# Out-projection weight units (from `U_SPLIT` on) streamed in two half-unit DMAs, with matching load, split and matmul waits

A Trainium2 kernel in raw Bass, reviewed for correctness before it was run.

## The reference

~~~python
import math
import jax, jax.numpy as jnp
from jax import lax
import numpy as np
D_MODEL = 2048
BATCH = 1
SEQ = 512
DEPTH = 1
HEAD_DIM = D_MODEL // 16
A_HEADS = 6
A_KV_HEADS = 2
A_GROUP = A_HEADS // A_KV_HEADS
A_WINDOW = 128
B_HEADS = 6
B_PATTERNS = ((128, 1), (512, 4), (2048, 16))
M_HEADS = 4
MEM_LEN = 256
BLOCK = 128
REL_BUCKETS = 32
REL_MAX_EXACT = 16
REL_MAX_DISTANCE = 2048
D_FF = 5632
CONV_WIDTH = 3
EPS = 1e-6
NEG = -1e30
A_Q = A_HEADS * HEAD_DIM
A_KV = A_KV_HEADS * HEAD_DIM
B_W = B_HEADS * HEAD_DIM
M_W = M_HEADS * HEAD_DIM
MIX_WIDTH = A_Q + B_W + M_W
IN_COLS = A_Q + 2 * A_KV + 3 * B_W + M_W
REL_HEADS = A_HEADS + B_HEADS
kernel_name = "hybrid_swa_sink_dilated_mem_convffn"
def rms_norm(x, g):
    xf = x.astype(jnp.float32)
    y = xf * lax.rsqrt(jnp.mean(xf * xf, axis=-1, keepdims=True) + EPS)
    return (y * g.astype(jnp.float32)).astype(x.dtype)
def rel_bucket(dist):
    n = jnp.maximum(dist, 0)
    nf = jnp.maximum(n, 1).astype(jnp.float32)
    large = REL_MAX_EXACT + (jnp.log(nf / REL_MAX_EXACT)
                             / math.log(REL_MAX_DISTANCE / REL_MAX_EXACT)
                             * (REL_BUCKETS - REL_MAX_EXACT)).astype(jnp.int32)
    large = jnp.minimum(large, REL_BUCKETS - 1)
    return jnp.where(n < REL_MAX_EXACT, n, large)
def rel_bias_block(table, dilation, n_kv, n_group):
    rel = jnp.arange(BLOCK)[:, None] + BLOCK - jnp.arange(2 * BLOCK)[None, :]
    b = table[rel_bucket(rel * dilation)]
    return jnp.moveaxis(b, -1, 0).reshape(n_kv, n_group, BLOCK, 2 * BLOCK).astype(jnp.float32)
def banded_attention(q, k, v, bias, max_dist, sink=None):
    N, L, KV, G, Dh = q.shape
    nb = L // BLOCK
    qb = q.reshape(N, nb, BLOCK, KV, G, Dh)
    def two_blocks(t):
        tb = t.reshape(N, nb, BLOCK, KV, Dh)
        prev = jnp.pad(tb, ((0, 0), (1, 0), (0, 0), (0, 0), (0, 0)))[:, :-1]
        return jnp.concatenate([prev, tb], axis=2)
    kb, vb = two_blocks(k), two_blocks(v)
    s = jnp.einsum('nbqhgd,nbkhd->nbhgqk', qb, kb,
                   preferred_element_type=jnp.float32) * (Dh ** -0.5)
    rel = jnp.arange(BLOCK)[:, None] + BLOCK - jnp.arange(2 * BLOCK)[None, :]
    key_pos = jnp.arange(nb)[:, None] * BLOCK + jnp.arange(2 * BLOCK)[None, :] - BLOCK
    valid = ((rel >= 0) & (rel <= max_dist))[None] & (key_pos >= 0)[:, None, :]
    s = jnp.where(valid[None, :, None, None], s + bias[None, None], NEG)
    m = jnp.max(s, axis=-1)
    if sink is not None:
        sk = sink.astype(jnp.float32).reshape(KV, G)[None, None, :, :, None]
        m = jnp.maximum(m, sk)
    p = jnp.exp(s - m[..., None])
    den = jnp.sum(p, axis=-1)
    if sink is not None:
        den = den + jnp.exp(sk - m)
    o = jnp.einsum('nbhgqk,nbkhd->nbqhgd', p.astype(v.dtype), vb,
                   preferred_element_type=jnp.float32)
    o = o / jnp.transpose(den, (0, 1, 4, 2, 3))[..., None]
    lse = jnp.transpose(m + jnp.log(den), (0, 1, 4, 2, 3))
    return o.reshape(N, L, KV, G, Dh), lse.reshape(N, L, KV, G)
def mixer_a(q, k, v, sinks, bias_a):
    Bn, S = q.shape[:2]
    qg = q.reshape(Bn, S, A_KV_HEADS, A_GROUP, HEAD_DIM)
    o, _ = banded_attention(qg, k, v, bias_a, A_WINDOW - 1, sinks)
    return o.reshape(Bn, S, A_Q).astype(q.dtype)
def mixer_b(q, k, v, table_b):
    Bn, S = q.shape[:2]
    outs, lses = [], []
    for window, dil in B_PATTERNS:
        span = window // dil
        unit = dil * BLOCK
        S_pad = -(-S // unit) * unit
        M = S_pad // dil
        def by_class(t):
            t = jnp.pad(t, ((0, 0), (0, S_pad - S), (0, 0), (0, 0)))
            t = t.reshape(Bn, M, dil, B_HEADS, HEAD_DIM).transpose(0, 2, 1, 3, 4)
            return t.reshape(Bn * dil, M, B_HEADS, HEAD_DIM)
        qc, kc, vc = by_class(q), by_class(k), by_class(v)
        bias = rel_bias_block(table_b, dil, B_HEADS, 1)
        o, lse = banded_attention(qc[:, :, :, None], kc, vc, bias, span)
        o = o.reshape(Bn, dil, M, B_HEADS, HEAD_DIM).transpose(0, 2, 1, 3, 4)
        o = o.reshape(Bn, S_pad, B_HEADS, HEAD_DIM)[:, :S]
        lse = lse.reshape(Bn, dil, M, B_HEADS).transpose(0, 2, 1, 3).reshape(Bn, S_pad, B_HEADS)[:, :S]
        outs.append(o)
        lses.append(lse)
    w = jax.nn.softmax(jnp.stack(lses, axis=0), axis=0)
    o = jnp.sum(w[..., None] * jnp.stack(outs, axis=0), axis=0)
    return o.reshape(Bn, S, B_W).astype(q.dtype)
def mixer_mem(q, mk, mv):
    Bn, S = q.shape[:2]
    s = jnp.einsum('bshd,bmhd->bhsm', q, mk,
                   preferred_element_type=jnp.float32) * (HEAD_DIM ** -0.5)
    p = jax.nn.softmax(s, axis=-1)
    o = jnp.einsum('bhsm,bmhd->bshd', p.astype(mv.dtype), mv)
    return o.reshape(Bn, S, M_W)
def conv_glu_ffn(h, w_up, conv_w, conv_b, w_down):
    u = h @ w_up
    c = lax.conv_general_dilated(u, conv_w[:, None, :].astype(u.dtype), window_strides=(1,),
                                 padding=[(CONV_WIDTH - 1, 0)],
                                 dimension_numbers=('NWC', 'WIO', 'NWC'),
                                 feature_group_count=2 * D_FF) + conv_b
    gate, val = jnp.split(c, 2, axis=-1)
    return (jax.nn.gelu(gate, approximate=True) * val) @ w_down
def setup_inputs(seed: int = 0) -> dict:
    key = jax.random.key(seed)
    ks = jax.random.split(key, 20)
    f32 = jnp.float32
    def nrm(k, shape, scale):
        return jax.random.normal(k, shape, f32) * scale
    def gain(k, shape):
        return 1.0 + 0.05 * jax.random.normal(k, shape, f32)
    return {
        "x": nrm(ks[0], (BATCH, SEQ, D_MODEL), 1.0),
        "mem": nrm(ks[1], (BATCH, MEM_LEN, D_MODEL), 1.0),
        "rel_bias": nrm(ks[2], (REL_BUCKETS, REL_HEADS), 0.2),
        "g_mix_pre": gain(ks[3], (DEPTH, D_MODEL)),
        "w_in": nrm(ks[4], (DEPTH, D_MODEL, IN_COLS), D_MODEL ** -0.5),
        "a_sinks": nrm(ks[5], (DEPTH, A_HEADS), 0.5),
        "g_mem": gain(ks[6], (DEPTH, D_MODEL)),
        "w_mem_kv": nrm(ks[7], (DEPTH, D_MODEL, 2 * M_W), D_MODEL ** -0.5),
        "g_out": gain(ks[8], (DEPTH, MIX_WIDTH)),
        "w_out": nrm(ks[9], (DEPTH, MIX_WIDTH, D_MODEL), MIX_WIDTH ** -0.5),
        "g_mix_post": gain(ks[10], (DEPTH, D_MODEL)),
        "g_ffn_pre": gain(ks[11], (DEPTH, D_MODEL)),
        "w_up": nrm(ks[12], (DEPTH, D_MODEL, 2 * D_FF), D_MODEL ** -0.5),
        "conv_w": nrm(ks[13], (DEPTH, CONV_WIDTH, 2 * D_FF), CONV_WIDTH ** -0.5),
        "conv_b": nrm(ks[14], (DEPTH, 2 * D_FF), 0.01),
        "w_down": nrm(ks[15], (DEPTH, D_FF, D_MODEL), D_FF ** -0.5),
        "g_ffn_post": gain(ks[16], (DEPTH, D_MODEL)),
    }
def reference(x, mem, rel_bias, g_mix_pre, w_in, a_sinks, g_mem, w_mem_kv, g_out, w_out,
              g_mix_post, g_ffn_pre, w_up, conv_w, conv_b, w_down, g_ffn_post):
    Bn, S, _ = x.shape
    splits = [A_Q, A_Q + A_KV, A_Q + 2 * A_KV, A_Q + 2 * A_KV + B_W,
              A_Q + 2 * A_KV + 2 * B_W, A_Q + 2 * A_KV + 3 * B_W]
    bias_a = rel_bias_block(rel_bias[:, :A_HEADS], 1, A_KV_HEADS, A_GROUP)
    table_b = rel_bias[:, A_HEADS:]
    for l in range(DEPTH):
        h = rms_norm(x, g_mix_pre[l])
        proj = h @ w_in[l]
        qa, ka, va, qb, kb, vb, qm = jnp.split(proj, splits, axis=-1)
        qa = qa.reshape(Bn, S, A_HEADS, HEAD_DIM)
        ka = ka.reshape(Bn, S, A_KV_HEADS, HEAD_DIM)
        va = va.reshape(Bn, S, A_KV_HEADS, HEAD_DIM)
        qb = qb.reshape(Bn, S, B_HEADS, HEAD_DIM)
        kb = kb.reshape(Bn, S, B_HEADS, HEAD_DIM)
        vb = vb.reshape(Bn, S, B_HEADS, HEAD_DIM)
        qm = qm.reshape(Bn, S, M_HEADS, HEAD_DIM)
        mkv = rms_norm(mem, g_mem[l]) @ w_mem_kv[l]
        mk, mv = jnp.split(mkv, 2, axis=-1)
        mk = mk.reshape(Bn, MEM_LEN, M_HEADS, HEAD_DIM)
        mv = mv.reshape(Bn, MEM_LEN, M_HEADS, HEAD_DIM)
        oa = mixer_a(qa, ka, va, a_sinks[l], bias_a)
        ob = mixer_b(qb, kb, vb, table_b)
        om = mixer_mem(qm, mk, mv)
        y = jnp.concatenate([
            rms_norm(oa, g_out[l, :A_Q]),
            rms_norm(ob, g_out[l, A_Q:A_Q + B_W]),
            rms_norm(om, g_out[l, A_Q + B_W:]),
        ], axis=-1) @ w_out[l]
        x = x + rms_norm(y, g_mix_post[l])
        h = rms_norm(x, g_ffn_pre[l])
        f = conv_glu_ffn(h, w_up[l], conv_w[l], conv_b[l], w_down[l])
        x = x + rms_norm(f, g_ffn_post[l])
    return x
_drawn_inputs = setup_inputs
def setup_inputs(seed=0):
    import zlib
    import numpy as np
    out = dict(_drawn_inputs(seed))
    spreads = {}
    factors = {'a_sinks': 8.0, 'conv_b': 6.922}
    for name, (base, spread) in spreads.items():
        noise = np.random.default_rng([zlib.crc32(name.encode()), seed]).standard_normal(out[name].shape)
        drawn = base * np.exp(spread * noise) if base else spread * noise
        out[name] = __import__('jax').numpy.asarray(drawn.astype(out[name].dtype))
    for name, factor in factors.items():
        out[name] = (out[name] * factor).astype(out[name].dtype)
    return out
~~~

## The kernel before

This version passed the check below.

Parts that the change does not touch are left out, as marked.

~~~python
import math
from contextlib import ExitStack
import numpy as np
import concourse.bass as bass
from concourse import mybir
F32 = mybir.dt.float32
F32R = mybir.dt.float32r
BF16 = mybir.dt.bfloat16
ACT = mybir.ActivationFunctionType
ALU = mybir.AluOpType
AX = mybir.AxisListType
P = 128
D = 2048
S = 512
MEM = 256
HD = 128
TT = S // P
KT = D // P
MT = MEM // P
A_HEADS, A_KV, B_HEADS, M_HEADS = 6, 2, 6, 4
HEADS = A_HEADS + B_HEADS + M_HEADS
A_Q = A_HEADS * HD
B_W = B_HEADS * HD
M_W = M_HEADS * HD
COL_QA = 0
COL_KA = A_Q
COL_VA = COL_KA + A_KV * HD
COL_QB = COL_VA + A_KV * HD
COL_KB = COL_QB + B_W
COL_VB = COL_KB + B_W
COL_QM = COL_VB + B_W
FF = 5632
FT = FF // P
REL_BUCKETS, REL_EXACT, REL_MAX = 32, 16, 2048
A_WINDOW = 128
B_PATTERNS = ((128, 1), (512, 4), (2048, 16))
EPS = 1e-6
NEG = -1e30
SCALE = HD ** -0.5
BLK = 512
UNIT = 2048
QTR = UNIT // 4
RLEN = 640
U_MEM = 0
U_V = U_MEM + 8
U_STRIPS = U_MEM + 4
U_KA = U_V + 8
U_QA = U_KA + 2
U_B = U_QA + 6
U_M = U_B + 12
U_OUT = U_M + 4
U_SPLIT = U_OUT + 8
U_FFN = U_SPLIT + 16
QK = KT // 2
HALF_S = S // 2
CHUNKS = FT // 2
N_PROD = 7
HPS = 2 * N_PROD
PAIRED = range(3, CHUNKS - 1)
H_DOWN = CHUNKS * HPS
N_PAIRS = FT // 2
N_PASS = 4
N_STEP = N_PASS * N_PAIRS
N_DOWN = 2 * N_STEP
LAST = N_STEP - 4
HALF_ORDER = ([(d, half) for d in range(LAST) for half in range(2)]
              + [(d, half) for half in range(2) for d in range(LAST, N_STEP)])
N_RING = N_DOWN - 4
# ... lines 69 to 71 left out
LEFT_OF = {P1: OP_A11, P2: OP_A12, P6: OP_S2, P5: OP_S1, P7: OP_S3, P3: OP_S4, P4: OP_A22}
LEFT_COUNT = (2, 4, 6, 7, 8, 9, 10)
EARLY = [(c, p, f) for c in range(2) for p in (P1, P2) for f in range(2)]
SEQ = EARLY + [(c, p, f) for c in range(CHUNKS) for p in range(N_PROD) for f in range(2)
               if (c, p, f) not in EARLY]
def place(c, p, f=0):
    return SEQ.index((c, p, f)) if c < 2 else HPS * c + 2 * p + f
SNAP_OF = (P1, P6, P5, P3)
SNAPS = [(0, 0, 0), (0, 0, 1), (0, 1, 0), (0, 1, 1), (0, 2, 0), (0, 2, 1), (1, 0, 0), (1, 0, 1),
# ... lines 81 to 87 left out
SA_OPS, SB_OPS = 4, 3
SA_SLOTS, SB_SLOTS = 14, 18
# ... lines 90 to 115 left out
ITEMS = left_items()
ITEM_OF = {}
for _i, (_w, _kind, _p, _slot, _free, _stage) in enumerate(ITEMS):
    ITEM_OF.setdefault((_kind, _p), []).append(_i)
ITEMS_AT = {}
# ... lines 121 to 130 left out
SUMS = ([(n, what, m) for n in range(2) for what, m in
# ... lines 132 to 135 left out
KEEPS = [(n, what, m) for n in range(2) for what in ("12", "21", "11") for m in range(2)]
# ... lines 137 to 140 left out
TAIL_T = (0, 1, 2, 3)
TASKS = ([("A", h, b) for h in range(A_HEADS) for b in range(TT)]
         + [("B", h, b) for h in range(B_HEADS) for b in range(TT)]
         + [("M", h, b) for h in range(M_HEADS) for b in range(TT)])
N_TASKS = len(TASKS)
N_A, N_B = A_HEADS * TT, B_HEADS * TT
# ... lines 147 to 164 left out
N_STEPS = N_TASKS + 2
STEP_AT, LONE = step_of_slot()
SLOT_NORM_M = 4 * U_OUT + N_STEPS - LONE - 1
ACC_MEM, ACC_V, ACC_PAIR = 0, 4, 12
N_ACC1 = ACC_PAIR + 24
TURN_H = ((0, 1, 2, 3, 4, 5, 6, 7), (0, 1, 4, 5, 2, 3, 6, 7))
TURN_MEM, TURN_MK, TURN_X, TURN_O = 0, 16, 18, 34
# ... lines 172 to 177 left out
NB_MEM, NB_X, NB_A, NB_B, NB_M, NB_Y = 0, 1, 2, 3, 4, 5
NB_F = NB_Y + 2 * TT
N_BATCH = NB_F + TT
SQ_MEM, SQ_X, SQ_A, SQ_B, SQ_M = 2, 5, 9, 13, 17
SQUARE_AT = {(0, 3): ("mem", 0), (1, 2): ("mem", 1), (2, 2): ("x", 0), (2, 3): ("x", 1), (3, 3): ("x", 2)}
X_SCALE_AT = {(5, 1): (0, 1), (6, 0): (2, 3)}
SLOT_TURN_X = 4 * U_V - 5
MEM_PIECES = (slice(0, BLK), slice(BLK, 2 * BLK), slice(2 * BLK, D))
# ... lines 186 to 192 left out
NORM_AT = norm_slots()
NORM = {"A": (NB_A, SQ_X, 0, A_HEADS, N_A), "B": (NB_B, SQ_A, A_HEADS, B_HEADS, N_A + N_B),
        "M": (NB_M, SQ_B, A_HEADS + B_HEADS, M_HEADS, N_TASKS)}
SQUARES = ([("y", c, t) for c in range(2) for t in range(TT)]
# ... lines 197 to 199 left out
YX_NORMS = (("y", 0), ("y", 1), ("x", 0), ("x", 1), ("y", 2), ("y", 3), ("x", 2), ("x", 3))
def out_unit(u):
    v = u - U_SPLIT
    if v < 0:
        return (u - U_OUT) // 4, (u - U_OUT) % 4, range(TT)
    return 2 + v % 8 // 4, v % 4, range(v // 8 * 2, v // 8 * 2 + 2)
def y_index(c, t):
    return 4 * c + t if c < 2 else 8 + 4 * (t // 2) + 2 * (c - 2) + t % 2
def y_ring(c, t):
    return t if c < 2 else 2 * (c - 2) + t % 2
def yx_square(what, a, b):
    return SQ_M + SQUARES.index((what, a, b))
def yx_batch(what, t):
    return NB_Y + YX_NORMS.index((what, t))
def ssq_col(n):
    if n >= SQ_M:
        what, a, b = SQUARES[n - SQ_M]
        n = SQ_M + (4 * a + b if what == "y" else 4 * TT + 2 * a + b)
    return n if n < SQ_X else n + 1
def raw_count(u):
    return 16 * (u // 2 + 1 + sum(1 for w in range(U_V, U_V + 4) if w <= u and w % 2 == u % 2))
def completions():
    out, count = [], 0
    def before_last():
        nonlocal count
        count += 1
        out.append(("acc", count))
    for c in range(2):
        before_last()
        out.append(("unit", U_MEM + 4 * c + 4))
    for first, chunks in ((U_V, 2), (U_KA, 0), (U_OUT, 2)):
        for c in range(chunks):
            for _ in range(3):
                before_last()
            out.append(("unit", first + 4 * c + 4))
        for u in range(U_KA, U_OUT, 2) if first == U_KA else ():
            before_last()
            out.append(("unit", u + 2))
    for i in range(4):
        before_last()
        out.append(("unit", U_SPLIT + 4 * i + 4))
    return out, count
COMPLETE, N_BEFORE = completions()
def acc_evacuated(u, r):
    q = 4 * u + r - 1
    if q < 0 or q == 4 * U_OUT - 1:
        return None
    u, r = q // 4, q % 4
    if u < U_V:
        if (u - U_MEM) % 4 == 3 and r % 2 == 1:
            return ACC_MEM + 2 * ((u - U_MEM) // 4) + r // 2
    elif u < U_KA:
        if (u - U_V) % 4 == 3:
            return ACC_V + 4 * ((u - U_V) // 4) + r
    elif u < U_OUT:
        if (u - U_KA) % 2 == 1 and r % 2 == 1:
            return ACC_PAIR + 2 * ((u - U_KA) // 2) + r // 2
    return None
def bias_tables():
    dist = (S - 1) - np.arange(RLEN)
    onehot = np.zeros((REL_BUCKETS + 2, RLEN), np.float32)
    for y, d in enumerate(dist):
# ... lines 262 to 268 left out
        onehot[REL_BUCKETS, y] = 0.0 if 0 <= d < A_WINDOW else NEG
        c = sum(1 for w, s in B_PATTERNS if d >= 0 and d % s == 0 and d // s <= w // s)
        onehot[REL_BUCKETS + 1, y] = math.log(c) if c else NEG
    users = np.zeros((2, A_HEADS + B_HEADS), np.float32)
# ... lines 273 to 275 left out
def build(nc, x, mem, rel_bias, g_mix_pre, w_in, a_sinks, g_mem, w_mem_kv, g_out, w_out,
# ... lines 277 to 281 left out
    w_mem_d = w_mem_kv.rearrange("l d n -> (l d) n")
    w_out_d = w_out.rearrange("l d n -> (l d) n")
    w_up_d = w_up.rearrange("l d n -> (l d) n")
    w_down_d = w_down.rearrange("l d n -> (l d) n")
# ... lines 286 to 288 left out
    with ExitStack() as ctx:
        def sb(name, shape, dt=F32):
            return ctx.enter_context(nc.sbuf_tensor(name, shape, dt))
        def overlay(*parts):
            with ExitStack() as place:
                return [place.enter_context(nc.sbuf_tensor(n, s, d)) for n, s, d in parts]
        def sem(name):
            return ctx.enter_context(nc.semaphore(name))
# ... lines 297 to 311 left out
        rstd = sb("rstd", [P, N_BATCH, TT])
        raw = sb("raw", [P, 2, UNIT])
        w_hi = sb("w_hi", [P, 2, UNIT], F32R)
        w_lo = sb("w_lo", [P, 2, UNIT], F32R)
# ... lines 316 to 321 left out
        (a22_both, u_gate, u_val, c_gate, c_val) = overlay(
            *left("a22"), ("u_gate", [P, 2, S], F32), ("u_val", [P, 2, S], F32),
            ("c_gate", [P, 2, S], F32), ("c_val", [P, 2, S], F32))
        (d_tok, f1) = overlay(("d_tok", [P, 4096], F32R), ("f1", [P, TT, 2, BLK], F32))
        tokens = sb("tokens", [P, TT * D])
        (mem_tok, hot, rel, stage, gain_stage, rsum) = overlay(
# ... lines 328 to 345 left out
        (_, g_row) = overlay(gap("skip_q", 24), ("g_row", [P, D], F32))
        (f0, _, d_snap) = overlay(("f0", [P, TT, 2, BLK], F32), gap("skip_raw", 16), ("d_snap", [P, 1536], F32R))
        strip_b = sb("strip_b", [P, B_HEADS, S])
        strip_a = sb("strip_a", [P, A_HEADS, 2 * P])
# ... lines 350 to 357 left out
        scrap = probs[:, :, :].rearrange("p a b -> p (a b)").bitcast(BF16)[:, 0:D]
        mk_tok = probs_t
        both = (a11_both, a12_both, s2_both, s1_both, s3_both, s4_both, a22_both)
        lefts = tuple((x[:, 0, :, :], x[:, 1, :, :]) for x in both)
        kept_p = [snaps[:, f, :, :].rearrange("p h n -> p (h n)") for f in range(2)]
        kept_u2 = (snaps[:, 2, :, :].rearrange("p h n -> p (h n)"), junk32[:, :])
        raw_q = [raw[:, i, :].rearrange("p (k n) -> p k n", n=2 * P) for i in range(2)]
        hp_raw = raw[:, :, :].rearrange("p s (h n) -> p (s h) n", h=2)
        ring = [ctx.enter_context(nc.psum_tensor(f"ring{i}", [P, BLK], F32)) for i in range(4)]
        side = [ctx.enter_context(nc.psum_tensor(f"side{i}", [P, BLK], F32)) for i in range(4)]
        score_ps, turn_ps, value_ps = side[0:2], side[2], side[3]
        reversed_bias = nc.dram_tensor("reversed_bias", [A_HEADS + B_HEADS, RLEN], F32)
        copies = nc.dram_tensor("copies", [A_HEADS + B_HEADS, P, RLEN], F32)
        x1_d = nc.dram_tensor("x1_d", [TT, P, D], F32)
        sa_d = nc.dram_tensor("sa_d", [N_PAIRS, P, SA_OPS, HALF_S], F32)
        t3_d = nc.dram_tensor("t3_d", [2, N_PAIRS, P, BLK], F32)
        sb_d = nc.dram_tensor("sb_d", [N_PAIRS, P, SB_OPS, HALF_S], F32)
        raw_in = [sem(f"raw_in{i}") for i in range(2)]
        mem_in, x_in = [sem(f"mem_in{i}") for i in range(3)], [sem(f"x_in{t}") for t in range(TT)]
        gain_mem_in = sem("gain_mem_in")
        gain_in, bias_in, conv_in, sinks_in = sem("gain_in"), sem("bias_in"), sem("conv_in"), sem("sinks_in")
        bias_out, copied = sem("bias_out"), sem("copied")
        strip_a_in, strip_b_in = sem("strip_a_in"), sem("strip_b_in")
        x_again, g_in, out_done = sem("x_again"), sem("g_in"), sem("out_done")
        b_in = {n: [sem(f"b{n}_in{i}") for i in range(2)] for n in ("11", "21", "12", "22")}
        early_in = [sem(f"early_in{i}") for i in range(3)]
        x1_out = [sem(f"x1_out{t}") for t in range(TT)]
        a_out = [sem(f"a_out{f}") for f in range(2)]
        s_out = [sem(f"s_out{i}") for i in range(3)]
        stage_in = [sem(f"stage_in{i}") for i in range(9)]
        down_in = [sem(f"down_in{i}") for i in range(4)]
        t3_out = [sem(f"t3_out{i}") for i in range(4)]
        mean_ready, diag_ready, row_added, row_kept = (sem("mean_ready"), sem("diag_ready"), sem("row_added"),
                                                       sem("row_kept"))
        x1_back, g_f_in = sem("x1_back"), sem("g_f_in")
        hi_done, lo_done, unit_used = sem("hi_done"), sem("lo_done"), sem("unit_used")
        acc_ready, acc_copied, acc_free = sem("acc_ready"), sem("acc_copied"), sem("acc_free")
        ident_ready = sem("ident_ready")
# ... lines 396 to 500 left out
        def seg(d, i, n=1):
            return raw_slots[d % 4][:, i * BLK:(i + n) * BLK]
        def blocks_in(d):
            return down_in[d % 4], sum(32 if k < 2 * N_PAIRS else 48 for k in range(d % 4, d + 1, 4))
        def block_sum_count(d, name):
            if d < 2 * N_PAIRS:
# ... lines 507 to 510 left out
        def half_width(e):
            return BLK if HALF_ORDER[e][1] and e >= 4 * N_PAIRS else 2 * BLK
        def half_source(e):
            d, half = HALF_ORDER[e]
            return seg(d, 2 * half, half_width(e) // BLK)
        def half_at(e):
            if e >= N_RING:
                first = 2 * BLK * (e - N_RING)
                return [late[:, at:at + BLK] for at in (first, first + BLK)]
            return [w[:, e % 4, 0:half_width(e)] for w in (hp_hi, hp_lo)]
        region = {"hi": act_hi[:, :, :].rearrange("p k n -> p (k n)"),
# ... lines 522 to 531 left out
        def left_op(kind, p, op, m):
            slot = p % SA_SLOTS if kind == "A" else p % SB_SLOTS
            cols = slice(op * HALF_S + m * P, op * HALF_S + (m + 1) * P)
            return [x[:, cols] for x in left_at(kind, slot)]
        def stage_at(i):
            kind, where = ITEMS[i][1], ITEMS[i][5]
# ... lines 538 to 545 left out
        def stage_sem(i):
            where = ITEMS[i][5]
            return stage_in[where], 16 * sum(1 for item in ITEMS[:i + 1] if item[5] == where)
        bank_x, bank_y, bank_v, bank_w = side[0:2], ring[2:4], ring[0:2], side[2:4]
        def f_at(n, m, what):
            row, col = int(what[0]) - 1, int(what[1]) - 1
            return (f0, f1)[n][:, m + 2 * row, col, :]
        def f_row(n, t):
            return (f0, f1)[n][:, t, :, :]
# ... lines 555 to 561 left out
        def _(sp):
            def rows(w, first, count, cols):
                return w[first:first + count * P, cols].rearrange("(k p) n -> p k n", p=P)
            def strips(u):
                h = u - U_STRIPS
                if h == 0:
# ... lines 568 to 572 left out
                    for head in (0, 1) if h == 1 else (h,):
                        sp.dma_start(copies[head], bass.AP(tensor=reversed_bias, offset=head * RLEN,
                                                           ap=[[0, P], [1, RLEN]])).then_inc(copied, 16)
                h = u - U_STRIPS - (A_HEADS + B_HEADS)
                if 0 <= h < A_HEADS + B_HEADS:
                    if h == 0:
                        sp.wait_ge(copied, 16 * (A_HEADS + B_HEADS))
                    dst, near = (strip_a[:, h, :], 2 * P) if h < A_HEADS else (strip_b[:, h - A_HEADS, :], S)
                    src = bass.AP(tensor=copies, offset=h * P * RLEN + S - near + P - 1,
                                  ap=[[RLEN - 1, P], [1, near]])
                    sp.dma_start(dst, src).then_inc(strip_a_in if h < A_HEADS else strip_b_in, 16)
            def load(u, src, n, part=slice(None)):
                if u >= 2:
                    sp.wait_ge(lo_done, 4 * (u - 1))
                sp.dma_start(raw[:, u % 2, :].rearrange("p (k n) -> p k n", n=n)[:, :, part],
                             src).then_inc(raw_in[u % 2], 16)
                if part.start != 0:
                    strips(u)
            sp.dma_start(gain_stage[:, 0, :], gain_row(g_mem)).then_inc(gain_mem_in, 16)
            def load_mem(i):
                sp.dma_start(mem_tok[:, :, MEM_PIECES[i]], mem_d[:, :, MEM_PIECES[i]]).then_inc(mem_in[i], 16)
            def load_x(t):
                sp.dma_start(x_tok[:, t, :], x_d[:, t, :]).then_inc(x_in[t], 16)
            def small_loads():
                for i, g in ((1, g_mix_pre), (2, g_out), (3, g_ffn_pre)):
                    sp.dma_start(gain_stage[:, i, :], gain_row(g)).then_inc(gain_in, 16)
                sp.dma_start(hot[:, :], onehot[:, :]).then_inc(bias_in, 16)
                sp.dma_start(rel[0:REL_BUCKETS, :], rel_bias[:, :]).then_inc(bias_in, 16)
                sp.dma_start(rel[REL_BUCKETS:, :], users[:, :]).then_inc(bias_in, 16)
                for i in range(3):
                    sp.dma_start(stage[0:2 * FT, i, :], conv_w_d[i]).then_inc(conv_in, 16)
                sp.dma_start(stage[0:2 * FT, 3, :], conv_b_d).then_inc(conv_in, 16)
                sp.dma_start(sinks[:, :], a_sinks.to_broadcast([P, A_HEADS])).then_inc(sinks_in, 16)
            load_mem(0)
            for u in range(U_V):
                c, kk = u // 4, u % 4
                load(u, rows(w_mem_d, kk * 4 * P, 4, slice(c * BLK, (c + 1) * BLK)), BLK)
                if u < 2:
                    load_mem(u + 1)
                if u == 1:
                    small_loads()
                if 2 <= u < 2 + TT:
                    load_x(u - 2)
            for u in range(U_V, U_KA):
                c, kk = (u - U_V) // 4, (u - U_V) % 4
                half = A_KV * HD
                if c == 0:
                    load(u, rows(w_in_d, kk * 4 * P, 4, slice(COL_VA, COL_VA + half)), BLK, slice(0, half))
                    load(u, rows(w_in_d, kk * 4 * P, 4, slice(COL_VB, COL_VB + half)), BLK, slice(half, BLK))
                else:
                    load(u, rows(w_in_d, kk * 4 * P, 4, slice(COL_VB + half, COL_VB + half + BLK)), BLK)
            def pair(u, col):
                for kh in range(2):
                    load(u + kh, rows(w_in_d, kh * 8 * P, 8, slice(col, col + 2 * P)), 2 * P)
            pair(U_KA, COL_KA)
            for i in range(3):
# ... lines 629 to 633 left out
                pair(U_M + 2 * i, COL_QM + 2 * i * P)
            def load_b(name, c, at):
                col = 2 * P * c + (FF if name[1] == "2" else 0)
                sp.dma_start(at[:, :, :], b_quarters[int(name[0]) - 1][:, :, col:col + 2 * P]
                             ).then_inc(b_in[name][c % 2], 16)
            def spill_x1(t):
                sp.wait_ge(x1_ready, 2 * t + 2)
                sp.dma_start(x1_d[t], resid[:, t, :]).then_inc(x1_out[t], 16)
            for u in range(U_OUT, U_FFN):
                c, kk, _ = out_unit(u)
                if u == U_OUT + 5:
                    sp.wait_ge(o_stored, N_TASKS)
                    load_b("11", 0, b11_at(0))
                if u == U_OUT + 7:
                    load_b("12", 0, b12_at)
                if u == U_FFN - 2:
                    spill_x1(0)
                    spill_x1(1)
                load(u, rows(w_out_d, kk * 4 * P, 4, slice(c * BLK, (c + 1) * BLK)), BLK)
            def load_early(i, name, at):
                col, row = (FF if name[1] == "2" else 0), int(name[0]) - 1
                sp.dma_start(early[at][:, :, :], b_quarters[row][:, :, (1 - i // 2) * 2 * P + col:
                             (1 - i // 2) * 2 * P + col + 2 * P]).then_inc(early_in[i], 16)
            sp.wait_ge(x1_out[0], 16)
            sp.wait_ge(h_scaled, 1)
            load_early(2, "22", 0)
            sp.wait_ge(x1_out[1], 16)
            sp.wait_ge(h_scaled, 2)
            load_early(1, "21", 1)
            sp.wait_ge(lo_done, 4 * (U_FFN - 1))
            load_b("22", 0, b22_at)
            sp.wait_ge(lo_done, 4 * U_FFN)
            load_b("21", 0, b21_at(0))
            sp.wait_ge(t_done, 2)
            load_early(0, "11", 0)
            spill_x1(2)
            spill_x1(3)
# ... lines 671 to 686 left out
            def load_down(d):
                v, p = pass_pair(d)
                k1, k2 = slice(2 * p * P, (2 * p + 1) * P), slice((2 * p + 1) * P, (2 * p + 2) * P)
                n1, n2 = [slice(h * D // 2 + v % 2 * BLK, h * D // 2 + v % 2 * BLK + BLK) for h in range(2)]
                s = d % 4
                if v < 2:
# ... lines 693 to 707 left out
            def load_item(i):
                _, kind, p, _, _, where = ITEMS[i]
                last = stage_before(i)
                if last is not None:
                    sp.wait_ge(a_lo_done, last + 1)
                elif where < 4:
# ... lines 714 to 792 left out
            for n, t in ((1, 0), (1, 1), (0, 0), (1, 2), (0, 1), (0, 2), (1, 3), (0, 3)):
                if n or t > 1:
                    sp.wait_ge(out_ready, t + 1 if t < 2 else 2 * t - n)
                else:
# ... lines 797 to 801 left out
        def _(pool):
# ... lines 803 to 806 left out
            for c in range(PAIRED[0], CHUNKS):
# ... lines 808 to 813 left out
                pool.dma_start(b12_at[:, :, :].rearrange("p k n -> p (k n)"),
                               raw[:, 0, :], accum_op=ALU.add).then_inc(t3_in, 16)
                pool.wait_ge(hp_lo_done, place(c, P6, 1) + 1)
                pool.wait_ge(*b_landed("21", c))
                pool.dma_start(raw[:, 1, :], b21_at(c)[:, :, :].rearrange("p k n -> p (k n)"),
                               accum_op=ALU.add).then_inc(t4_in, 16)
        @block.scalar
        def _(act):
            def square(src, width, n):
                if n > 0:
                    act.wait_ge(squared, n)
                act.activation(junk[:, 0:width], src, ACT.Square,
                               accum_out=ssq[:, ssq_col(n):ssq_col(n) + 1]).then_inc(squared, 1)
            def take_root(b, n=TT):
                act.wait_ge(ms_ready, b + 1)
                act.activation(root[:, b, 0:n], mean_sq[:, b, 0:n], ACT.Sqrt).then_inc(root_ready, 1)
            def split_hi(u, r):
                s = u % 2
                if r == 0:
                    act.wait_ge(raw_in[s], raw_count(u))
                    if u >= 2:
                        act.wait_ge(unit_used, u - 1)
                act.activation(w_hi[:, s, r * QTR:(r + 1) * QTR], raw[:, s, r * QTR:(r + 1) * QTR],
                               ACT.Copy).then_inc(hi_done, 1)
            def turn_to_hi(n, dst, gain):
                act.wait_ge(turned, n + 1)
                act.activation(dst, turn_bank(n)[:, 0:dst.shape[-1]], ACT.Copy,
                               scale=gain).then_inc(turn_hi, 1)
            def copy_acc(n):
                wait_complete(act, n)
                src, scale = ring[n % 4], 1.0
                if n < ACC_V:
                    c, t = n // 2, n % 2
                    dst, scale = (mk_tok, mv)[c][:, t, :], rstd[:, NB_MEM, t:t + 1]
                    act.wait_ge(rstd_ready, NB_MEM + 1)
                elif n < ACC_PAIR:
                    c, t = (n - ACC_V) // 4, n % 4
                    if n == ACC_V:
                        act.wait_ge(turned, TURN_X + KT)
                    dst = v_tok[:, t, c * BLK:(c + 1) * BLK]
                else:
                    i, j = (n - ACC_PAIR) // 2, n % 2
# ... lines 856 to 892 left out
            def y_square(c, t):
                wait_complete(act, N_ACC1 + y_index(c, t))
                square(ring[y_ring(c, t)][:, :], BLK, yx_square("y", c, t))
            def x1_square(t, half):
                act.wait_ge(x1_ready, 2 * t + half + 1)
                square(resid[:, t, half * D // 2:(half + 1) * D // 2], D // 2, yx_square("x", t, half))
            def scale_h(t, cols):
                b = yx_batch("x", t)
                act.wait_ge(rstd_ready, b + 1)
                act.activation(x_tok[:, t, cols], resid[:, t, cols], ACT.Copy,
                               scale=rstd[:, b, 0:1]).then_inc(h_scaled_act, 1)
            def h_from_psum(half, pair):
# ... lines 905 to 913 left out
            def h_to_hi(op, batch):
# ... lines 915 to 917 left out
                else:
                    act.wait_ge(h_ready_dve, 4 * batch + 4)
                act.wait_ge(unit_used, U_SPLIT + 13)
                left_to_hi(lefts[op][0][:, 4 * batch:4 * batch + 4, :].rearrange("p k (t n) -> p k t n", t=2),
                           h_t(0, k0, 4))
# ... lines 923 to 954 left out
            for u in range(U_FFN - 1):
                for r in range(4):
# ... lines 957 to 960 left out
                    if (u, r) in SQUARE_AT:
                        what, t = SQUARE_AT[u, r]
                        if what == "mem":
                            for landed in mem_in:
                                act.wait_ge(landed, 16)
                            square(mem_tok[:, t, :], D, t)
                        else:
# ... lines 968 to 980 left out
                    n = acc_evacuated(u, r)
                    if n is not None:
                        copy_acc(n)
                    k = 4 * u + r - SLOT_TURN_X
# ... lines 985 to 990 left out
                    k = turned_in(u, r)
                    if k is not None:
                        turn_to_hi(TURN_O + k, act_hi[:, k, :], gains[:, 2, k:k + 1])
                    if U_OUT <= u < U_SPLIT and (u - U_OUT) % 4 == 3:
                        y_square((u - U_OUT) // 4, r)
                    if u >= U_SPLIT:
                        split_step(u - U_SPLIT, r)
                if u == U_OUT - 1:
                    copy_acc(N_ACC1 - 1)
# ... lines 1000 to 1245 left out
        def _(dve):
# ... lines 1247 to 1252 left out
            def split_lo(u, r):
# ... lines 1254 to 1256 left out
                dve.tensor_tensor(w_lo[:, s, q], raw[:, s, q], w_hi[:, s, q].bitcast(F32),
                                  ALU.subtract).then_inc(lo_done, 1)
            def total(dst, a, b):
                dve.tensor_tensor(dst, a, b, ALU.add).then_inc(t_done, 1)
# ... lines 1261 to 1359 left out
            def x1_stats(t):
# ... lines 1361 to 1366 left out
                dve.scalar_tensor_tensor(out=mean_sq[:, yx_batch("x", t), 0:1], in0=ssq[:, c + 1:c + 2],
                                         scalar=1.0 / D, in1=mean0[:, t:t + 1], op0=ALU.mult,
                                         op1=ALU.add).then_inc(ms_ready, 1)
            def scale_h(t, cols=slice(0, D)):
                dve.wait_ge(x1_ready, 2 * t + 2)
                dve.tensor_scalar(x_tok[:, t, cols], resid[:, t, cols], rstd[:, yx_batch("x", t), 0:1], None,
# ... lines 1373 to 1383 left out
            def h_to_lo(op, batch):
                k0 = QK * (op == OP_A12) + 4 * batch
                hi, lo = [w[:, 4 * batch:4 * batch + 4, :].rearrange("p k (t n) -> p k t n", t=2) for w in lefts[op]]
                dve.wait_ge(unit_used, U_SPLIT + 14)
                left_to_lo(LEFT_COUNT[op] - 1 + batch, lo, h_t(0, k0, 4), hi)
            def split_step(v, r):
# ... lines 1390 to 1805 left out
        def _(pe):
# ... lines 1807 to 1810 left out
            def tokens_quarter(u, r, k0, n, first, last, before=None, ks=range(4)):
                s = u % 2
                for k in ks:
                    if before is not None:
                        before(k0 + k)
                    mm = three(ring[n % 4][:, :], act_hi[:, k0 + k, r * P:(r + 1) * P],
                               act_lo[:, k0 + k, r * P:(r + 1) * P],
                               w_hi[:, s, k * BLK:(k + 1) * BLK], w_lo[:, s, k * BLK:(k + 1) * BLK],
                               first and k == 0, last and k == 3)
                return mm
            def pair_quarter(s, kh, r, bank, before=None):
                j = r // 2
                for k in range(4 * (r % 2), 4 * (r % 2) + 4):
                    if before is not None:
                        before(k)
                    c = slice(k * 2 * P + j * P, k * 2 * P + (j + 1) * P)
                    mm = three(bank[:, :], w_hi[:, s, c], w_lo[:, s, c], act_hi[:, 8 * kh + k, :],
                               act_lo[:, 8 * kh + k, :], kh == 0 and k == 0, kh == 1 and k == 7)
# ... lines 1829 to 1939 left out
            for k in range(4):
                if k == 3:
                    pe.wait_ge(gains_ready, 1)
                turn_mem(k)
            for u in range(U_FFN):
                if u < U_MEM + 4:
                    pe.wait_ge(turn_free, TURN_MEM + 4 * (u + 1))
                if U_OUT <= u < U_OUT + 4:
                    if u == U_OUT + 3:
                        pe.wait_ge(o_scaled, 3 * TT)
                        for k in range(12, KT):
                            turn_o(k)
                if u == U_MEM + 5:
                    pe.wait_ge(conv_ready, 2)
                    pe.wait_ge(acc_copied, 2)
                    for i in range(2):
                        turn(TURN_MK + i, [mk_tok[:, t, h * HD:(h + 1) * HD]
                                           for h in (2 * i, 2 * i + 1) for t in range(MT)])
                if u > 0:
                    pe.wait_ge(lo_done, 4 * (u + 1))
                for r in range(4):
                    if u == 0 and r < 2:
                        pe.wait_ge(lo_done, 2 * (r + 1))
                    if u < U_MEM + 3 and r < 2:
                        if u < 2 and r == 0:
                            pe.wait_ge(mem_in[u + 1], 16)
                        for k in range(4 * (u + 1) + 2 * r, 4 * (u + 1) + 2 * r + 2):
                            turn_mem(k)
                    if (u, r) == (U_MEM + 1, 2):
                        bias_by_distance()
                    if (u, r) == (U_MEM + 2, 2):
                        conv_columns()
                    k = 4 * u + r - SLOT_TURN_X
                    if 0 <= k < KT:
                        if k == 0:
                            pe.wait_ge(x_scaled, TT // 2)
                            pe.wait_ge(x_scaled_act, TT // 2)
                        turn(TURN_X + k, [x_tok[:, t, k * P:(k + 1) * P] for t in range(TT)])
                    if 4 * u + r in STEP_AT:
                        step(STEP_AT[4 * u + r])
                    k = turned_in(u, r)
                    if k is not None:
                        if k == 0:
                            pe.wait_ge(o_scaled, TT)
# ... lines 1984 to 1989 left out
                    if u < U_V:
                        c, kk, t = u // 4, u % 4, r // 2
                        n = ACC_MEM + 2 * c + t
                        for k in (2 * (r % 2), 2 * (r % 2) + 1):
                            K = 4 * kk + k
                            mm = three(ring[n % 4][:, :], m_hi[:, K, t * P:(t + 1) * P],
                                       m_lo[:, K, t * P:(t + 1) * P],
                                       w_hi[:, u % 2, k * BLK:(k + 1) * BLK],
                                       w_lo[:, u % 2, k * BLK:(k + 1) * BLK], K == 0, K == KT - 1)
                        done = kk == 3 and r % 2 == 1
                    elif u < U_KA:
                        if u < U_V + 4 and r == 0:
                            pe.wait_ge(turn_free, TURN_X + 4 * (u - U_V + 1))
                        c, kk = (u - U_V) // 4, (u - U_V) % 4
                        n = ACC_V + 4 * c + r
                        if kk == 0:
                            pe.wait_ge(acc_copied, n - 3)
                        mm = tokens_quarter(u, r, 4 * kk, n, kk == 0, kk == 3)
                        done = kk == 3
                    elif u < U_OUT:
                        i, kh = (u - U_KA) // 2, (u - U_KA) % 2
# ... lines 2011 to 2015 left out
                    else:
                        c, kk, ts = out_unit(u)
                        if u < U_SPLIT:
                            t, ks = r, range(4)
                        else:
                            t, ks = ts[r // 2], range(r % 2 * 2, r % 2 * 2 + 2)
                        if kk == 0 and c > 0 and ks[0] == 0:
                            pe.wait_ge(acc_free, bank_freed(c, t))
                        if u == U_SPLIT + 12 and r == 0:
                            pe.wait_ge(h_scaled, 2)
                            turn_h(0, range(4))
                        if u == U_SPLIT + 13 and r == 2:
                            turn_h(0, range(4, 8))
                        mm = tokens_quarter(u, t, 4 * kk, y_ring(c, t), kk == 0, kk == 3,
                                            turned_o if c == 0 and r == 0 else None, ks)
                        done = kk == 3 and ks[-1] == 3
                    if r == 3:
                        mm.then_inc(unit_used, 1)
# ... lines 2034 to 2046 left out
            def product(c, p, f):
# ... lines 2048 to 2076 left out
                for k in range(QK):
                    if c == 0 and f == 0 and p <= P6 and k % 4 == 0:
                        pe.wait_ge(left_lo, LEFT_COUNT[LEFT_OF[p]] - 1 + k // 4)
                    w = slice(k * P, (k + 1) * P)
                    first, last = k == 0 and p not in (P6, P5, P3, P4), k == QK - 1
                    if c in PAIRED:
                        mm = two(bank, both[LEFT_OF[p]][:, :, k, :], hp_hi[:, h % 4, w], hp_lo[:, h % 4, w], first, last)
# ... lines 2084 to 2116 left out
            def down_product(d, name, m):
# ... lines 2118 to 2124 left out
                hi, lo = left_op("AB"[v // 2], p, op, m)
                w_hi_, w_lo_ = [x[:, at * BLK:(at + 1) * BLK] for x in half_at(HALF_ORDER.index((d, half)))]
                return three(bank_of(v, name, m)[:, :], hi, lo, w_hi_, w_lo_, j == 0, j == N_PAIRS - 1)
            for d in range(N_STEP - 4):
# ... lines 2129 to 2154 left out
def kernel(**inputs):
# ... lines 2156 to 2162 left out
    for name, a in [(n, inputs[n]) for n in names] + [("onehot", onehot), ("users", users)]:
        a = np.ascontiguousarray(a)
        arrays[f"in_{name}"] = a
        args.append(nc.dram_tensor(f"in_{name}", a.shape, mybir.dt.from_np(a.dtype), kind="ExternalInput").ap())
    args.append(nc.dram_tensor("out", (1, S, D), F32, kind="ExternalOutput").ap())
# ... lines 2168 to 2171 left out
~~~

## The change

For the last sixteen output-projection units, each 2048-column weight unit now arrives as two DMAs of two row blocks each. The second DMA completes on a new semaphore pair, `half_in`. Each half is issued as soon as the same half of the slot has been split. The scalar engine starts splitting when the first half lands, and the tensor engine starts multiplying when the first two quarters are split. The aim is to shorten the stall at each unit boundary without changing any arithmetic.

~~~diff
--- before.py
+++ after.py
@@ -215,10 +215,14 @@
     if n >= SQ_M:
         what, a, b = SQUARES[n - SQ_M]
         n = SQ_M + (4 * a + b if what == "y" else 4 * TT + 2 * a + b)
     return n if n < SQ_X else n + 1
+def in_halves(u):
+    return u >= U_SPLIT
 def raw_count(u):
-    return 16 * (u // 2 + 1 + sum(1 for w in range(U_V, U_V + 4) if w <= u and w % 2 == u % 2))
+    return 16 * sum((2 if U_V <= w < U_V + 4 else 1) for w in range(u % 2, u + 1, 2))
+def half_count(u):
+    return 16 * sum(in_halves(w) for w in range(u % 2, u + 1, 2))
 def completions():
     out, count = [], 0
     def before_last():
         nonlocal count
@@ -372,8 +376,9 @@
         sa_d = nc.dram_tensor("sa_d", [N_PAIRS, P, SA_OPS, HALF_S], F32)
         t3_d = nc.dram_tensor("t3_d", [2, N_PAIRS, P, BLK], F32)
         sb_d = nc.dram_tensor("sb_d", [N_PAIRS, P, SB_OPS, HALF_S], F32)
         raw_in = [sem(f"raw_in{i}") for i in range(2)]
+        half_in = [sem(f"half_in{i}") for i in range(2)]
         mem_in, x_in = [sem(f"mem_in{i}") for i in range(3)], [sem(f"x_in{t}") for t in range(TT)]
         gain_mem_in = sem("gain_mem_in")
         gain_in, bias_in, conv_in, sinks_in = sem("gain_in"), sem("bias_in"), sem("conv_in"), sem("sinks_in")
         bias_out, copied = sem("bias_out"), sem("copied")
@@ -587,8 +592,17 @@
                 sp.dma_start(raw[:, u % 2, :].rearrange("p (k n) -> p k n", n=n)[:, :, part],
                              src).then_inc(raw_in[u % 2], 16)
                 if part.start != 0:
                     strips(u)
+            def load_parts(u, w, row, cols):
+                n = 2
+                for k in range(0, 4, n):
+                    if u >= 2:
+                        sp.wait_ge(lo_done, 4 * (u - 2) + k + n)
+                    landed = (half_in if k else raw_in)[u % 2]
+                    sp.dma_start(raw[:, u % 2, k * BLK:(k + n) * BLK].rearrange("p (k n) -> p k n", n=BLK),
+                                 rows(w, row + k * P, n, cols)).then_inc(landed, 16)
+                strips(u)
             sp.dma_start(gain_stage[:, 0, :], gain_row(g_mem)).then_inc(gain_mem_in, 16)
             def load_mem(i):
                 sp.dma_start(mem_tok[:, :, MEM_PIECES[i]], mem_d[:, :, MEM_PIECES[i]]).then_inc(mem_in[i], 16)
             def load_x(t):
@@ -648,9 +662,12 @@
                     load_b("12", 0, b12_at)
                 if u == U_FFN - 2:
                     spill_x1(0)
                     spill_x1(1)
-                load(u, rows(w_out_d, kk * 4 * P, 4, slice(c * BLK, (c + 1) * BLK)), BLK)
+                if in_halves(u):
+                    load_parts(u, w_out_d, kk * 4 * P, slice(c * BLK, (c + 1) * BLK))
+                else:
+                    load(u, rows(w_out_d, kk * 4 * P, 4, slice(c * BLK, (c + 1) * BLK)), BLK)
             def load_early(i, name, at):
                 col, row = (FF if name[1] == "2" else 0), int(name[0]) - 1
                 sp.dma_start(early[at][:, :, :], b_quarters[row][:, :, (1 - i // 2) * 2 * P + col:
                              (1 - i // 2) * 2 * P + col + 2 * P]).then_inc(early_in[i], 16)
@@ -830,8 +847,11 @@
             def split_hi(u, r):
                 s = u % 2
                 if r == 0:
                     act.wait_ge(raw_in[s], raw_count(u))
+                elif r == 2 and in_halves(u):
+                    act.wait_ge(half_in[s], half_count(u))
+                if r == 0:
                     if u >= 2:
                         act.wait_ge(unit_used, u - 1)
                 act.activation(w_hi[:, s, r * QTR:(r + 1) * QTR], raw[:, s, r * QTR:(r + 1) * QTR],
                                ACT.Copy).then_inc(hi_done, 1)
@@ -1954,13 +1974,13 @@
                     pe.wait_ge(acc_copied, 2)
                     for i in range(2):
                         turn(TURN_MK + i, [mk_tok[:, t, h * HD:(h + 1) * HD]
                                            for h in (2 * i, 2 * i + 1) for t in range(MT)])
-                if u > 0:
+                if u > 0 and not in_halves(u):
                     pe.wait_ge(lo_done, 4 * (u + 1))
                 for r in range(4):
-                    if u == 0 and r < 2:
-                        pe.wait_ge(lo_done, 2 * (r + 1))
+                    if (u == 0 or in_halves(u)) and r < 2:
+                        pe.wait_ge(lo_done, 4 * u + 2 * (r + 1))
                     if u < U_MEM + 3 and r < 2:
                         if u < 2 and r == 0:
                             pe.wait_ge(mem_in[u + 1], 16)
                         for k in range(4 * (u + 1) + 2 * r, 4 * (u + 1) + 2 * r + 2):
~~~

## The check

The check is the build for the chip, then a run in the instruction-level simulator with its race detector on. The run must end, and the outputs must be finite and agree with the reference within bounds. The ways it can end:

A. it passes
B. a data race: two accesses to the same memory (SBUF, PSUM or DRAM) that nothing orders, a PSUM bank conflict among them
C. a semaphore race: a wait that different increments can meet, or an increment or clear that is not ordered with a wait and can change what the wait sees
D. deadlock or hang: instructions wait on each other for ever, whether the build finds the cycle, the simulator stops, or the run times out
E. NaN or inf turns up in an output or on the way
F. wrong values: finite, but they differ from the reference by more than the check allows
G. a read of memory that was never written or still holds another tile's data, or an access out of bounds
H. the build refuses the kernel: no space, an operand or instruction that the hardware rules do not allow, or a check of the builder such as low-precision accumulation
I. the chip stops the program with an error

## The review, before the run

The constants give `U_OUT`=40, `U_SPLIT`=48 and `U_FFN`=64, so `in_halves` covers units 48 to 63.

**Refilling `raw` while in flight (highest risk).** Block k of a unit occupies columns `k*BLK:(k+1)*BLK`. That is quarter r=k, since `QTR` equals `BLK`.
- The first half of unit u overwrites quarters 0 and 1 after `lo_done` ≥ 4(u-2)+2. The second half overwrites quarters 2 and 3 after 4(u-2)+4.
- For u=48 these are 186 and 188, and unit 46 contributes increments 185 to 188.
- `split_lo` reads `raw` and `w_hi` and increments once per quarter. It needs the scalar engine's `hi_done`, so both readers of a quarter have finished.
- The scalar engine may still read quarters 2 and 3 of unit u-2 while 0 and 1 are refilled, but those bytes are disjoint.

**`raw_in` and `half_in` counts.** The new `raw_count` equals the old formula: 16 per unit of the same parity, plus 16 more for each of units 8 to 11. A split unit still adds 16 to `raw_in`.
- `half_count(48)` is 16 and `half_count(62)` is 128, which matches eight second halves on slot 0.
- The first half of u+2 is issued after `lo_done` ≥ 4u+2, behind the scalar wait on `raw_in` at r=0.
- The second half of u+2 needs 4u+4, behind the `half_in` wait at r=2. No two DMAs in flight share a semaphore.

**Scalar split.** Quarters 0 and 1 follow the `raw_in` wait. Quarter 2 waits for `half_in`, and quarter 3 follows in program order. `act.wait_ge(unit_used, u - 1)` still runs at r=0, before any write to `w_hi`.

**Tensor waits.** From unit 48 on, `ks = range(r % 2 * 2, r % 2 * 2 + 2)`. So r=0 reads quarters 0 and 1 under `lo_done` ≥ 4u+2, and r=1 reads 2 and 3 under 4u+4. The steps r=2 and r=3 reread the same quarters for the second token tile. Unit 0 already used this partial wait.

**Ordering lost by the weaker tensor wait (least trusted place).** The old wait for all four quarters also ordered earlier scalar and vector work before the unit.
- Ring reuse keeps `pe.wait_ge(acc_free, bank_freed(c, t))`.
- The tightest case is (48, 0), which overwrites `ring[0]` after `y_square(1, 0)` read it. The scalar loop stops at `U_FFN - 1`, which indicates that it splits unit u+1 during unit u. Then `y_square(1, 0)` at (47, 0) precedes `split_hi(48, 1)`, which 194 still implies.
- `ring[1]` is written at r=2, after the 196 wait.
- Rings 0 and 1 are reused at unit 56, and rings 2 and 3 at unit 60, about four units after their groups end.
- `turn_h` at unit 60 keeps its `h_scaled` wait.
- `acc_ready` at r=1 and `unit_used` at r=3 come after the full `lo_done` wait, so their consumers learn no less than before.

**Deadlock.** Every wait is equal to or weaker than its predecessor, and the second half waits for exactly what the whole load waited for. The spills before unit 62 keep their place. No new cycle arises.

**Into the FFN.** `load_b("22", …)` waits for 252 and `load_b("21", …)` for 256. Both halves of units 62 and 63 have landed and been split by then.

**Shapes, build and numerics.** Source and destination are both [128, 2, 512] fp32, and `row + k * P` gives the same rows as before. `rows` and `strips` are in scope, and `strips(u)` does nothing for u ≥ 48. Two more semaphores likely fit: about 70 are visible, plus some hidden, against the 256 on the core, of which some are reserved. Matmul order and start flags are unchanged.

What remains is hidden code: a vector loop that does not split quarters in order, or a consumer relying on the old full-unit wait. The visible signatures and counts speak against both.

Chances: A 91%, B 4%, C 1%, D 1%, E 0.5%, F 1%, G 0.5%, H 0.5%, I 0.5%.
Forecast: A.

## The result

The version passed the check. It also gave the right result on a Trainium2 chip.

## An earlier try

An earlier version of this change failed with a semaphore race:

~~~text
SemaphoreRace: Activation (I-2448) waits for semaphore $100 raw_in0 >= 432, which can be met by SP (I-205) (incremented it to 432) and also by SP (I-207) (incremented it to 448): on hardware the wait may pass after either.
~~~

From that version to this one:

~~~diff
--- before.py
+++ after.py
@@ -212,22 +212,22 @@
 def yx_batch(what, t):
     return NB_Y + YX_NORMS.index((what, t))
 def ssq_col(n):
     if n >= SQ_M:
         what, a, b = SQUARES[n - SQ_M]
         n = SQ_M + (4 * a + b if what == "y" else 4 * TT + 2 * a + b)
     return n if n < SQ_X else n + 1
 def in_halves(u):
     return u >= U_SPLIT
-def pieces(u):
-    return 2 if in_halves(u) or U_V <= u < U_V + 4 else 1
 def raw_count(u):
-    return 16 * sum(pieces(w) for w in range(u % 2, u + 1, 2))
+    return 16 * sum((2 if U_V <= w < U_V + 4 else 1) for w in range(u % 2, u + 1, 2))
+def half_count(u):
+    return 16 * sum(in_halves(w) for w in range(u % 2, u + 1, 2))
 def completions():
     out, count = [], 0
     def before_last():
         nonlocal count
         count += 1
         out.append(("acc", count))
     for c in range(2):
         before_last()
         out.append(("unit", U_MEM + 4 * c + 4))
@@ -371,18 +371,19 @@
         side = [ctx.enter_context(nc.psum_tensor(f"side{i}", [P, BLK], F32)) for i in range(4)]
         score_ps, turn_ps, value_ps = side[0:2], side[2], side[3]
         reversed_bias = nc.dram_tensor("reversed_bias", [A_HEADS + B_HEADS, RLEN], F32)
         copies = nc.dram_tensor("copies", [A_HEADS + B_HEADS, P, RLEN], F32)
         x1_d = nc.dram_tensor("x1_d", [TT, P, D], F32)
         sa_d = nc.dram_tensor("sa_d", [N_PAIRS, P, SA_OPS, HALF_S], F32)
         t3_d = nc.dram_tensor("t3_d", [2, N_PAIRS, P, BLK], F32)
         sb_d = nc.dram_tensor("sb_d", [N_PAIRS, P, SB_OPS, HALF_S], F32)
         raw_in = [sem(f"raw_in{i}") for i in range(2)]
+        half_in = [sem(f"half_in{i}") for i in range(2)]
         mem_in, x_in = [sem(f"mem_in{i}") for i in range(3)], [sem(f"x_in{t}") for t in range(TT)]
         gain_mem_in = sem("gain_mem_in")
         gain_in, bias_in, conv_in, sinks_in = sem("gain_in"), sem("bias_in"), sem("conv_in"), sem("sinks_in")
         bias_out, copied = sem("bias_out"), sem("copied")
         strip_a_in, strip_b_in = sem("strip_a_in"), sem("strip_b_in")
         x_again, g_in, out_done = sem("x_again"), sem("g_in"), sem("out_done")
         b_in = {n: [sem(f"b{n}_in{i}") for i in range(2)] for n in ("11", "21", "12", "22")}
         early_in = [sem(f"early_in{i}") for i in range(3)]
         x1_out = [sem(f"x1_out{t}") for t in range(TT)]
@@ -587,24 +588,25 @@
                     sp.dma_start(dst, src).then_inc(strip_a_in if h < A_HEADS else strip_b_in, 16)
             def load(u, src, n, part=slice(None)):
                 if u >= 2:
                     sp.wait_ge(lo_done, 4 * (u - 1))
                 sp.dma_start(raw[:, u % 2, :].rearrange("p (k n) -> p k n", n=n)[:, :, part],
                              src).then_inc(raw_in[u % 2], 16)
                 if part.start != 0:
                     strips(u)
             def load_parts(u, w, row, cols):
-                n = 4 // pieces(u)
+                n = 2
                 for k in range(0, 4, n):
                     if u >= 2:
                         sp.wait_ge(lo_done, 4 * (u - 2) + k + n)
+                    landed = (half_in if k else raw_in)[u % 2]
                     sp.dma_start(raw[:, u % 2, k * BLK:(k + n) * BLK].rearrange("p (k n) -> p k n", n=BLK),
-                                 rows(w, row + k * P, n, cols)).then_inc(raw_in[u % 2], 16)
+                                 rows(w, row + k * P, n, cols)).then_inc(landed, 16)
                 strips(u)
             sp.dma_start(gain_stage[:, 0, :], gain_row(g_mem)).then_inc(gain_mem_in, 16)
             def load_mem(i):
                 sp.dma_start(mem_tok[:, :, MEM_PIECES[i]], mem_d[:, :, MEM_PIECES[i]]).then_inc(mem_in[i], 16)
             def load_x(t):
                 sp.dma_start(x_tok[:, t, :], x_d[:, t, :]).then_inc(x_in[t], 16)
             def small_loads():
                 for i, g in ((1, g_mix_pre), (2, g_out), (3, g_ffn_pre)):
                     sp.dma_start(gain_stage[:, i, :], gain_row(g)).then_inc(gain_in, 16)
@@ -838,23 +840,22 @@
                 if n > 0:
                     act.wait_ge(squared, n)
                 act.activation(junk[:, 0:width], src, ACT.Square,
                                accum_out=ssq[:, ssq_col(n):ssq_col(n) + 1]).then_inc(squared, 1)
             def take_root(b, n=TT):
                 act.wait_ge(ms_ready, b + 1)
                 act.activation(root[:, b, 0:n], mean_sq[:, b, 0:n], ACT.Sqrt).then_inc(root_ready, 1)
             def split_hi(u, r):
                 s = u % 2
-                if in_halves(u):
-                    if r % 2 == 0:
-                        act.wait_ge(raw_in[s], raw_count(u) - 16 * (r == 0))
-                elif r == 0:
+                if r == 0:
                     act.wait_ge(raw_in[s], raw_count(u))
+                elif r == 2 and in_halves(u):
+                    act.wait_ge(half_in[s], half_count(u))
                 if r == 0:
                     if u >= 2:
                         act.wait_ge(unit_used, u - 1)
                 act.activation(w_hi[:, s, r * QTR:(r + 1) * QTR], raw[:, s, r * QTR:(r + 1) * QTR],
                                ACT.Copy).then_inc(hi_done, 1)
             def turn_to_hi(n, dst, gain):
                 act.wait_ge(turned, n + 1)
                 act.activation(dst, turn_bank(n)[:, 0:dst.shape[-1]], ACT.Copy,
                                scale=gain).then_inc(turn_hi, 1)
~~~

## Which parts matter

Each of these was run through the same check:

- the change without its part at lines 1958 to 1962 (from `if u > 0:`) of the kernel before: passed the check

## Why

**Completion counts of the two halves.** This is the place that an earlier try got wrong, and it decides the question. That try put both halves on `raw_in`, and `split_hi` waited for `raw_count(u) - 16` at r=0.

Unit 48 is the first split unit on slot 0. The even units 0 to 46 are 24 units, and units 8 and 10 load twice, so `raw_in[0]` stands at 26 × 16 = 416 before it. The first half brings it to 432 and the second to 448. The scalar engine waited for 432, which is the value in the tool message.

The second half needed only `lo_done` ≥ 4·46+4 = 188, the end of unit 46's split. Nothing tied it to the scalar engine having passed the wait for unit 48. Both halves could be in flight, so 16 increments did not prove that the first half had landed.

The version under review uses `landed = (half_in if k else raw_in)[u % 2]`. Each semaphore of a slot then has one transfer in flight in these units:
- The next first half on the slot waits for `lo_done` ≥ 4u+2. Quarters 0 and 1 are split only after the `raw_in` wait at r=0.
- The next second half waits for 4u+4, which lies behind `act.wait_ge(half_in[s], half_count(u))` at r=2.

The counts agree. `raw_count` still gives 16 per unit, and 32 for units 8 to 11. `half_count` gives 16 at units 48 and 49 and 128 at units 62 and 63.

**Two transfers on one semaphore in units 8 to 11.** These remain on `raw_in`, and they are safe for another reason. The wait asks for the sum of both, and the next load on the slot waits for `lo_done` at the end of this unit's split, so no later transfer can fill the count before both have landed.

**Refilling `raw`.** Block k of a split unit fills exactly quarter k, because `QTR` equals `BLK`. The issue wait `4 * (u - 2) + k + n` covers the quarters about to be overwritten. Dropping `+ n` would let a half land on quarters not yet split (not run).

**The earlier start of the tensor engine.** In these units `ks = range(r % 2 * 2, r % 2 * 2 + 2)`, so r=0 reads blocks 0 and 1 under `lo_done` ≥ 4u+2. Step r=1 reads blocks 2 and 3 under 4u+4.

A threshold at `U_OUT` in `in_halves` would have broken this. Units 40 to 47 use `ks = range(4)`, and in units 44 to 47 r=0 would read blocks whose split it had not waited for (not run).

The version without this part also passed, with the old full-unit wait in its place. The tensor change is therefore not needed for correctness. The pass of the full version shows that the weaker wait did no harm under the check either.

**What is not settled.** The first lines of `split_lo`, the function `bank_freed` and the vector loop are left out. That `lo_done` implies a passed scalar wait rests partly on the visible read of `w_hi` and on the detector's silence. No timing is shown, so whether the stall at unit boundaries shrank is open.

## On a chip

On the chip up to 16 DMA engines finish a transfer independently, so its count can mix with that of another transfer on the same semaphore; the Trainium skill's page "DMA: Bandwidth & Descriptors" describes this. The reported chip run gave the right result, but right values alone would not prove that no ordering is missing; for the landing of the halves, that rests on the separate semaphores and the issue waits in the code.

## The review in hindsight

The forecast was right. The step that decided it is the paragraph on counts, which ends "No two DMAs in flight share a semaphore." It traced each half's issue wait back to the scalar wait on the same semaphore, and that is the property the earlier try lacked.

Two remarks remain. Read for the whole kernel, the sentence is too broad: units 8 to 11 put two loads on one `raw_in`, as the paired `load(u, ...)` calls show. They rely on the wait asking for the sum.

The ranking can be questioned, though a pass does not show it wrong. "Ordering lost by the weaker tensor wait (least trusted place)" names the part without which the change still passed. The split completion counts, where the neighbouring version failed, came second and were found right. The review did not work out what a shared semaphore would have allowed at unit 48.

## What to carry to other kernels

When one load is cut into two DMAs, check whether any wait asks for only the first part's count. If the second part can be issued before that wait has passed, and nothing orders its issue after the first part's completion, both must not increment the same semaphore, because the count can be met by either. Where one wait asks for the sum of both, check that no further transfer on that semaphore can be issued before that wait has passed, unless its issue is ordered after the completion of both; where a wait asks for a partial sum, give the parts separate semaphores or issue the second part after that wait or after the first part's completion. For each semaphore, trace the next issue back to the wait that consumed the previous increment.
